# A change to a kernel

A Trainium2 kernel in raw Bass. Each change is traced through the code before it is run; then its result is given, and at the end why.

## The inputs

From the reference program:

~~~python
D_MODEL = 1024
BATCH = 1
SEQ = 512
DEPTH = 2
DEC_BATCH = 8
DEC_SEQ = 1
PAST_LEN = 1024
PAGE_SIZE = 128
DN_HEADS = 4
DN_DK = 128
DN_DV = 128
DN_CONV = 4
DN_CHUNK = 64
DA_HEADS = 4
DA_DH = 64
DA_DV = 2 * DA_DH
FFN_DIM = ((8 * D_MODEL // 3 + 127) // 128) * 128
PLE_DIM = 256
Q_BLOCK = 128
RMS_EPS = 1e-6
DN_QK = DN_HEADS * DN_DK
DN_V = DN_HEADS * DN_DV
DN_CONV_CH = 2 * DN_QK + DN_V
DA_QK = DA_HEADS * 2 * DA_DH
DA_V = DA_HEADS * DA_DV
IN_WIDTHS = (DN_CONV_CH, DN_V, DN_HEADS, DN_HEADS, DA_QK, DA_QK, DA_V, D_MODEL, D_MODEL)
D_IN = DN_CONV_CH + DN_V + 2 * DN_HEADS + 2 * DA_QK + DA_V + 2 * D_MODEL
kernel_name = "hybrid_deltanet_diffattn_macaron_step"
~~~

The reference program's inputs, by name, type and shape:

~~~text
x_prompt: float32 [1, 512, 1024]
x_sample: float32 [8, 1, 1024]
cache_k: float32 [2, 80, 128, 4, 128]
cache_v: float32 [2, 80, 128, 4, 128]
state_delta: float32 [2, 8, 4, 128, 128]
state_conv: float32 [2, 8, 3, 1536]
page_table: int32 [8, 8]
p_prompt: float32 [2, 1, 512, 256]
p_sample: float32 [2, 8, 1, 256]
norm_ffn1: float32 [2, 1024]
ffn1_w1: float32 [2, 1024, 2816]
ffn1_w3: float32 [2, 1024, 2816]
ffn1_w2: float32 [2, 2816, 1024]
norm_mix: float32 [2, 1024]
w_in: float32 [2, 1024, 5640]
dn_conv_w: float32 [2, 4, 1536]
dn_a_log: float32 [2, 4]
dn_dt_bias: float32 [2, 4]
dn_norm: float32 [2, 128]
da_lambda_q1: float32 [2, 64]
da_lambda_k1: float32 [2, 64]
da_lambda_q2: float32 [2, 64]
da_lambda_k2: float32 [2, 64]
da_norm: float32 [2, 128]
w_a: float32 [2, 512, 1024]
w_b: float32 [2, 512, 1024]
w_o: float32 [2, 1024, 1024]
norm_ffn2: float32 [2, 1024]
ffn2_w1: float32 [2, 1024, 2816]
ffn2_w3: float32 [2, 1024, 2816]
ffn2_w2: float32 [2, 2816, 1024]
norm_ple: float32 [2, 1024]
w_ple_gate: float32 [2, 1024, 1024]
w_ple: float32 [2, 256, 1024]
norm_final: float32 [1024]
~~~

## The kernel

This version passes the check below. Parts that the changes do not touch are left out, as marked.

~~~python
import math
from contextlib import ExitStack
import numpy as np
import concourse.bass as bass
from concourse import mybir
ALU = mybir.AluOpType
ACT = mybir.ActivationFunctionType
AXX = mybir.AxisListType.X
F32 = mybir.dt.float32
R32 = mybir.dt.float32r
I32 = mybir.dt.int32
P = 128
D = 1024
KD = D // P
SEQ = 512
NSEQ = 8
T = SEQ + NSEQ
HT = T // 2
DEPTH = 2
H = 4
# ... lines 21 to 35 left out
U_CONV, U_Z, U_Q, U_K, U_V, NU = 0, 12, 16, 20, 24, 28
# ... lines 37 to 44 left out
LV = 6
# ... lines 46 to 49 left out
M_CMAT = M_BIAS + PAST
M_OWN = M_CMAT + NSEQ * H
# ... lines 52 to 55 left out
NCM = M_SM + 4
# ... lines 57 to 105 left out
        self.sem, self.steps, self.iters, self.bias, self.count = sem, steps, iters, bias, 0
    def at(self, step, layer, i=0):
        n = len(self.steps)
        return layer * (self.iters * n) + i * n + (self.bias + self.steps.index(step) + 1)
    def on(self, step, layer):
        self.count = self.count + 1
        assert self.at(step, layer) == self.bias + self.count, (step, layer, self.count)
        return self.sem
# ... lines 114 to 116 left out
def hybrid_trunk(nc, A, O):
    ctx = ExitStack()
    with ctx:
        base = [(nc.sbuf_base + 31) // 32 * 32]
        def at(name, shape, dt, offset):
            return nc.alloc_sbuf_tensor_at(name, shape, dt, offset=offset)
# ... lines 123 to 152 left out
        pt_at = top.at
# ... lines 154 to 157 left out
        tb_at = top.at
# ... lines 159 to 166 left out
        U = mix.sb("U", [P, NU, T])
        cm_at = mix.at
        CM = mix.sb("CM", [P, NCM])
# ... lines 170 to 185 left out
        qa = mix.sb("qa", [P, H, 32])
        ownx = mix.sb("ownx", [P, NSEQ])
        own, mxs, nms, eo, ls, cf = (mix.sb(n, [P, 1]) for n in ("own", "mxs", "nms", "eo", "ls", "cf"))
# ... lines 189 to 218 left out
        S, Sd, vn = hr.sb("S", [P, 2, H, P]), hr.sb("Sd", [P, H, P]), hr.sb("vn", [P, 2, 2 * P])
        assert hr.at <= raw_at
        aT = at("aT", [P, 4, SEQ], F32, pt_at)
        assert tmp_at + size([P, 2, T]) >= pt_at + 8192
        st = (st0, st1)
        Lx, Lb = (at(n, [P, SEQ], F32, tmp_at + 2048 * m) for m, n in enumerate(("Lx", "Lb")))
# ... lines 225 to 234 stand in the diff
        Mh = at("Mh", [P, KD, T], R32, g_at + 8 * T * 4)
        sg = at("sg", [P, 2, KD, T], F32, cm_at)
        Ml = at("Ml", [P, KD, T], R32, cm_at)
# ... lines 238 to 246 left out
        ps = ctx.enter_context(nc.psum_tensor("ps", [P, 8, 512], F32))
# ... lines 248 to 250 left out
        def sem(name):
            return ctx.enter_context(nc.semaphore(name))
# ... lines 253 to 281 left out
        def track(name, steps, iters=1, bias=0):
            return Track(sem(name), steps.split(), iters, bias)
        levels = range(1, LV)
        loads = sem("loads")
        x_load = [sem(f"x_load{n}") for n in range(4)]
        start_dve, start_act = sem("start_dve"), sem("start_act")
        y_ready = sem("y_ready")
        cv_ready = sem("cv_ready")
        cv_done = sem("cv_done")
        cm_load, ba_load, sc_load = sem("cm_load"), sem("ba_load"), sem("sc_load")
        tail_out, s_out, kv_out, st_out = (sem(n) for n in ("tail_out", "s_out", "kv_out", "st_out"))
        st_load, p_load = [sem("st_load0"), sem("st_load1")], sem("p_load")
        k_load = [sem(f"k_load{n}") for n in range(4)]
        t_pe = track("t_pe", "ba tok gcum sab")
        t_dve = track("t_dve", "csam ba bt ax g kdx sexp sab")
        t_act = track("t_act", "csam w beta softplus decays asam")
        t_pool = track("t_pool", "w")
        l_act = track("l_act", "sq0 sq1 rt0 rt1", 4)
        l_pe = track("l_pe", "sum0 sum1", 4)
        l_dve = track("l_dve", "n0 n1", 4)
        def per(steps, *of):
# ... lines 303 to 309 stand in the diff
                      + " ".join(f"w{l}0 w{l}1 u{l}0 u{l}1" for l in levels) + " o0 o1 o2 o3")
        d_pool = track("d_pool", " ".join(f"m{l}0 m{l}1" for l in range(LV)))
# ... lines 312 to 318 stand in the diff
        NI = 4 * H
        def item(i):
            return f"{i // 4}{i % 4}"
        def stage(i, turned, tok, now, out):
            return ((f" {out}{(i - 6) // 4}" if i >= 6 and i % 4 == 2 else "") + (f" {turned}{item(i - 2)}" if i > 1 else "")
                    + (f" {tok}{i // 4}" if i < NI and i % 4 == 1 and i > 1 else "") + (f" {now}{item(i)}" if i < NI else ""))
        a_pe = track("a_pe", "vt0" + "".join(stage(i, "at", "vt", "score", "out") for i in range(NI + 2)) + " out3")
        a_dve = track("a_dve", " ".join((f"attn{item(i - 1)} " if i else "") + (f"max{item(i)}" if i < NI else "") for i in range(NI + 1)))
        a_act = track("a_act", "vt0" + "".join(stage(i, "at", "vt", "exp", "out") for i in range(NI + 2)) + " out3")
        n_act = track("n_act", " ".join(f"rt{k - 1} sq{k} yh{k - 1}" if k else "sq0" for k in range(8)) + " rt7 yh7")
        n_pe = track("n_pe", " ".join(f"sum{k}" for k in range(8)))
        n_dve = track("n_dve", " ".join(f"y{k} yl{k}" for k in range(8)))
        g_act = track("g_act", " ".join(f"s{n}" for n in range(8)) + " h0 h1 h2 h3")
        g_dve = track("g_dve", "m0 l0 m1 l1 m2 l2 m3 l3")
        p_act = track("p_act", "hi")
        p_dve = track("p_dve", "lo")
        e_act = track("e_act", "s", 4)
        e_dve = track("e_dve", "x", 4)
        block = ctx.enter_context(nc.Block())
        def cache_pages(sp_, cache, L, t):
            s, half = (t % NSEQ, t // NSEQ) if t < 16 else ((t - 16) // 2, t % 2)
            for g in range(4):
                pg = sp_.value_load(pages[0:1, s * NPAGE + half * 4 + g:s * NPAGE + half * 4 + g + 1],
                                    min_val=0, max_val=A["cache_v"].shape[1] - 1)
                sp_.dma_start(kb[t % 4][:, g, :], cache[L, bass.ds(pg, 1)].rearrange("o p c -> p (o c)")
# ... lines 344 to 347 left out
        def _(sp_):
            def load(L, n, p, src, cols=2048):
                sp_.wait_ge(split_done, L * NB + (n + 1))
                half = cols // 2
                for a0 in (0, half):
                    sp_.dma_start(raw[:, p, a0:a0 + half], src[:, a0:a0 + half]).then_inc(raw_ready[p], 16)
            def dyn(w, L, i):
                return w[L, bass.ds(i, 1)].rearrange("o p c -> p (o c)")
# ... lines 356 to 366 left out
                sp_.dma_start(st[b][:, :, :], A["state_delta"][L, 4 * b:4 * b + 4].rearrange("s h k v -> k s h v")
                              ).then_inc(st_load[b], 16)
            def state_store(L, b):
                sp_.wait_ge(s_dve.sem, s_dve.at(f"o{b}3", L))
                sp_.dma_start(O["delta_sample"][L, 4 * b:4 * b + 4].rearrange("s h k v -> k s h v"), st[b][:, :, :]
                              ).then_inc(st_out, 16)
            for n in range(4):
                sp_.dma_start(X[:, 2 * n:2 * n + 2, :], A["x"][:, 2 * n:2 * n + 2, :]).then_inc(x_load[n], 16)
                if n == 0:
                    sp_.dma_start(par[:, :], A["par"][:, 0:G_LAM]).then_inc(loads, 16)
                    sp_.dma_start(CC[:, :], A["const_core"]).then_inc(loads, 16)
# ... lines 378 to 381 left out
            for L in range(DEPTH):
# ... lines 383 to 385 left out
                sp_.dma_start(CM[:, :], A["const_mix"]).then_inc(cm_load, 16)
# ... lines 387 to 391 left out
                sp_.dma_start(O["conv_tail"][L], rawtail[:, :, :]).then_inc(tail_out, 16)
                sp_.dma_start(O["conv_old"][L], scin[:, :, 8:24]).then_inc(tail_out, 16)
                seq(L, B_IN + 10, B_IN + 14)
                sp_.wait_ge(evac, L * NE + 42 + FREE)
                sp_.dma_start(O["kv"][L], U[:, U_K:U_K + 2 * H, :]).then_inc(kv_out, 16)
# ... lines 397 to 403 left out
                for t in range(2, 4):
                    cache_pages(sp_, A["cache_k"], L, t)
# ... lines 406 to 412 stand in the diff
                    cache_pages(sp_, A["cache_v"], L, t)
                    if t == 19:
                        state_store(L, 1)
                    if t == 23:
                        sp_.wait_ge(st_out, L * 32 + 32)
                        load(L, B_GATE, 0, A["w_gate"][L, 0])
                sp_.wait_ge(d_dve.sem, d_dve.at("s7", L))
                for b in range(2):
                    sp_.dma_start(O["delta_prompt"][L, 0, b:H:2].rearrange("h k v -> k h v"), Sfin[:, 2 * b:2 * b + 2, :]
                                  ).then_inc(s_out, 16)
# ... lines 423 to 437 left out
                if L + 1 < DEPTH:
# ... lines 439 to 442 left out
                sp_.dma_start(O["y"][:, 2 * n:2 * n + 2, :], yT[:, 2 * n:2 * n + 2, :]).then_inc(outs, 16)
            sp_.wait_ge(outs, 64)
            sp_.wait_ge(tail_out, DEPTH * 32)
            sp_.wait_ge(s_out, DEPTH * 32)
            sp_.wait_ge(kv_out, DEPTH * 16)
            sp_.wait_ge(st_out, DEPTH * 32)
        def eq(x):
            return x.unsqueeze(2).broadcast_to([x.shape[0], x.shape[1], P])
        def heads(x):
            return x.unsqueeze(1).broadcast_to([P, H, P])
        def bank4(b):
# ... lines 454 to 466 left out
        def rows(o):
            return CM[:, o:o + CH].unsqueeze(1).broadcast_to([P, 2 * H, CH])
# ... lines 469 to 474 left out
        def _(pe):
            def product(slot, cols, ks, ms, rh, rl, bank, starts=True, stops=True, before=None, k0=0, at=0, done=block_done):
                for k in range(ks):
                    if before:
                        before(k)
                    for m in range(ms):
                        o = at + k * cols + m * P
                        h, l = whi[:, slot, o:o + P], wlo[:, slot, o:o + P]
                        for n, (w, x) in enumerate(((h, rh), (h, rl), (l, rh))):
                            for c in range(2):
                                last = nc.tensor.matmul(ps[:, bank + 2 * m + c, 0:HT], w,
                                                        x[:, k0 + k, c * HT:(c + 1) * HT],
# ... lines 487 to 495 left out
            def block8(L, n, u, p, nj, k=KD, rh=Hh, rl=Hl, first=False, k0=0):
# ... lines 497 to 500 left out
                product(p, 256, k, 2, rh, rl, 4 * p, before=h_wait(L, nj) if first else None, k0=k0)
# ... lines 502 to 551 left out
            for L in range(DEPTH):
# ... lines 553 to 603 left out
                def decay(G):
                    pe.wait_ge(d_dve.sem, d_dve.at(f"z{G}", L))
                    if G:
                        pe.wait_ge(d_act.sem, d_act.at("l0", L))
                    else:
                        pe.wait_ge(l_act.sem, l_act.at("rt1", L, 3))
                    nc.tensor.matmul(ps[:, 4, :], CM[:, M_GT:M_GT + P], Zx[:, :], start=True, stop=True).then_inc(d_pe.on(f"e{G}", L), 1)
                def grams(G):
                    if G:
                        pe.wait_ge(d_dve.sem, d_dve.at("nt0", L))
# ... lines 614 to 622 left out
                def expand(G, b):
                    if G or b:
                        pe.wait_ge(d_act.sem, d_act.at("x00" if b and not G else f"x{G}0" if b else "x01", L))
# ... lines 626 to 630 left out
                def tokens(p):
# ... lines 632 to 634 left out
                    else:
                        pe.wait_ge(d_dve.sem, d_dve.at(f"kd{p - 2}", L))
                        pe.wait_ge(d_act.sem, d_act.at(f"vt{p - 2}", L))
# ... lines 638 to 649 left out
                def invert_first(G):
                    pe.wait_ge(d_pool.sem, d_pool.at(f"m0{G}", L))
                    if G:
                        pe.wait_ge(d_dve.sem, d_dve.at("kd3", L))
                        pe.wait_ge(d_act.sem, d_act.at("vt2", L))
                    else:
                        pe.wait_ge(d_act.sem, d_act.at("x11", L))
                        pe.wait_ge(d_dve.sem, d_dve.at("nt1", L))
# ... lines 658 to 662 left out
                    cells(TB[G], n0, lambda r, c: CM[r, M_I64:M_I64 + CH], False, False).then_inc(d_pe.on(f"t0{G}", L), 1)
                def invert_low(l, G):
                    pe.wait_ge(d_pool.sem, d_pool.at(f"m{l}{G}", L))
                    pe.wait_ge(d_dve.sem, d_dve.at(f"t{l - 1}{G}", L))
                    if l > 1:
                        pe.wait_ge(d_act.sem, d_act.at(f"w{l - 1}{G}", L))
                    cells(WB[G], NTl[:, G, l % 2, :], lambda r, c: Tm[r, G, c], True, True).then_inc(d_pe.on(f"w{l}{G}", L), 1)
                def invert(l, G):
                    pe.wait_ge(d_act.sem, d_act.at(f"w{l}{G}", L))
                    pe.wait_ge(d_act.sem, d_act.at(f"u{l - 1}{G}", L))
                    if l < LV - 1:
                        cells(TB[G], Ui[:, G, :], lambda r, c: W[r, G, c], False, l == LV - 2).then_inc(d_pe.on(f"t{l}{G}", L), 1)
                    cells(UB[G], W[:, G, :], lambda r, c: Ui[r, G, c], False, l == LV - 1).then_inc(d_pe.on(f"u{l}{G}", L), 1)
                def kcd(G):
                    pe.wait_ge(d_act.sem, d_act.at(f"u5{G}", L))
                    for x in range(4):
                        for h in range(H):
                            b = h % 2
                            last = nc.tensor.matmul(ps[:, (TB, WB)[b][G], cell(x, h)], Ke[part(b), 2 * G + x // 2, wide(x % 2, h)],
                                                    Ui[part(b), G, cell(x, h)], start=True, stop=True)
                    last.then_inc(d_pe.on(f"kc{G}", L), 1)
                def state_read(b):
# ... lines 685 to 687 left out
                    else:
                        pe.wait_ge(s_dve.sem, s_dve.at("cols", L))
                        pe.wait_ge(d_act.sem, d_act.at("vt3", L))
# ... lines 691 to 697 left out
                    last.then_inc(s_pe.on(f"r{b}", L), 1)
                def state_turn(b):
                    pe.wait_ge(s_dve.sem, s_dve.at(f"u{b}", L))
                    tr(ps[0:16, 3, 64:192], bk[:, 4 * b:4 * b + 4, :].rearrange("p s h -> p (s h)"))
                    tr(ps[0:16, 3, 192:320], ucol[:, :, :].rearrange("p s h -> p (s h)")).then_inc(s_pe.on(f"t{b}", L), 1)
                def state_outer(b, s):
                    pe.wait_ge(s_dve.sem, s_dve.at(f"o{b}{s - 1}" if s else f"m{b}", L))
                    nc.tensor.matmul(ps[:, 3, :], bkm[:, s, :], Uz[:, :, :].rearrange("p h c -> p (h c)"), start=True, stop=True
# ... lines 706 to 719 stand in the diff
                                                start=s == 0, stop=s == NSEQ - 1)
                    last.then_inc(q_pe.on(f"k{t}", L), 1)
                def probs():
                    pe.wait_ge(q_dve.sem, q_dve.at("c", L))
                    pe.wait_ge(d_dve.sem, d_dve.at("kc0", L))
                    for g in range(NPAGE):
                        nc.tensor.matmul(ps[:, 7, 32 * g:32 * g + 32], Es[:, g * P:(g + 1) * P], Cm[:, :], start=True, stop=True)
                    nc.tensor.matmul(ps[:, 7, 256:288], ones, Co[:, :], start=True, stop=True).then_inc(q_pe.on("p", L), 1)
                def value(j):
                    s, half = j // 2, j % 2
                    cache_ready(pe, L, 16 + j)
                    if j == 0:
                        pe.wait_ge(q_dve.sem, q_dve.at("pz", L))
                        pe.wait_ge(s_dve.sem, s_dve.at("o13", L))
                    for g in range(4):
                        last = nc.tensor.matmul(ps[32 * g:32 * g + 32, 3, :], Pz[:, 4 * half + g, 32 * s:32 * s + 32], kb[j % 4][:, g, :],
                                                start=j == 0, stop=j == 15)
                    last.then_inc(q_pe.on(f"v{j}", L), 1)
                def sample_out():
                    pe.wait_ge(q_act.sem, q_act.at("os", L))
                    for h in range(H):
                        last = nc.tensor.matmul(ps[:, 3, h * NSEQ:(h + 1) * NSEQ], Osb[:, h * P:(h + 1) * P],
                                                CM[:, M_SEL + h * NSEQ:M_SEL + (h + 1) * NSEQ], start=True, stop=True)
                    last.then_inc(q_pe.on("so", L), 1)
                def att_tok(h):
                    if h:
                        pe.wait_ge(a_act.sem, a_act.at(f"at{h - 1}3", L))
                    else:
                        pe.wait_ge(q_dve.sem, q_dve.at("max", L))
                    for t in range(4):
                        last = tr(ps[:, 6, t * P:(t + 1) * P], U[:, U_V + h, t * P:(t + 1) * P])
                    last.then_inc(a_pe.on(f"vt{h}", L), 1)
                def att_scores(h, q):
# ... lines 753 to 755 left out
                    else:
                        pe.wait_ge(d_dve.sem, d_dve.at("kc0", L))
# ... lines 758 to 768 left out
                def att_out(h):
# ... lines 770 to 772 left out
                    else:
                        pe.wait_ge(q_dve.sem, q_dve.at("pz", L))
# ... lines 775 to 778 left out
                def scan_new(n):
                    G, x = n // 4, n % 4
                    if n:
                        pe.wait_ge(d_dve.sem, d_dve.at(f"s{n - 1}", L))
                    else:
                        pe.wait_ge(d_dve.sem, d_dve.at("kc1", L))
                        pe.wait_ge(d_act.sem, d_act.at("u51", L))
                    for a in range(2):
# ... lines 787 to 790 left out
                        if n:
                            for h in (2 * a, 2 * a + 1):
                                last = nc.tensor.matmul(ps[part(h % 2), 0, wide(0, h)], U[:, 4 + h, CH * n:CH * (n + 1)],
                                                        S[:, n % 2, turn(h), :], start=False, stop=True)
                    last.then_inc(d_pe.on(f"vn{n}", L), 1)
                def scan_state(n):
                    pe.wait_ge(d_dve.sem, d_dve.at(f"vn{n}", L))
                    if n % 2 == 0 and n:
                        pe.wait_ge(d_act.sem, d_act.at(f"o{n // 2 - 1}", L))
                    for h in range(H):
                        b = part(h % 2)
                        last = nc.tensor.matmul(ps[:, 1 + h % 2, wide(0, h)], Kd[b, n // 2, wide(n % 2, h)], vn[b, n % 2, wide(0, h)],
                                                start=True, stop=True)
                    last.then_inc(d_pe.on(f"ds{n}", L), 1)
                def scan_out(n):
# ... lines 806 to 808 left out
                    for a in range(2):
                        if n:
                            for h in (2 * a, 2 * a + 1):
                                nc.tensor.matmul(out(h), S[:, n % 2, turn(h), :], U[:, h, CH * n:CH * (n + 1)], start=True, stop=False)
                        for h in (2 * a, 2 * a + 1):
                            b = part(h % 2)
                            last = nc.tensor.matmul(out(h), vn[b, n % 2, wide(0, h)], attnT[b, G, cell(x, h)], start=n == 0, stop=True)
# ... lines 816 to 825 left out
                grams(1)
                expand(1, 0)
# ... lines 828 to 865 stand in the diff
                        att_out((i - 6) // 4)
                    if i > 1:
                        att_tr(*divmod(i - 2, 4))
                    if i < NI:
# ... lines 870 to 873 left out
                    if i > 1 and i % 2 == 0 and i <= NI:
                        scan_out(i // 2 - 1)
                    if i < NI:
# ... lines 877 to 889 stand in the diff
                pe.wait_ge(d_act.sem, d_act.at("o3", L))
                def head_sum(k):
# ... lines 892 to 900 left out
                def gate_mid(j):
                    head_sum(j)
                    if j == 0:
                        pe.wait_ge(q_dve.sem, q_dve.at("o", L))
# ... lines 905 to 908 left out
                for i in range(4):
                    n, u = B_GATE + 8 + i, 52 + 2 * i
                    split_ready(L, n)
                    for j in range(2):
# ... lines 913 to 915 left out
                        product(n % 2, 256, 4, 2, Yh, Yl, 4 * j, k0=4 * j, at=1024 * j, done=block_done if j else a_done)
# ... lines 917 to 957 left out
        def _(act):
# ... lines 959 to 1006 left out
            for L in range(DEPTH):
# ... lines 1008 to 1016 left out
                A_(U[:, 0:NCONV, SEQ:T], csam[:, :, :], ACT.Silu).then_inc(t_act.on("csam", L), 1)
                act.wait_ge(ba_load, L * 16 + 16)
                A_(wbah[:, :, :], wba[:, :, :], ACT.Copy).then_inc(t_act.on("w", L), 1)
                def l2_squares(i):
                    for p in range(2):
                        if i:
                            act.wait_ge(l_pe.sem, l_pe.at(f"sum{p}", L, i - 1))
                        A_(tb[:, p, :], U[:, i + 4 * p, :], ACT.Square).then_inc(l_act.sem, 1)
# ... lines 1025 to 1061 left out
                def decay(G):
                    act.wait_ge(d_pe.sem, d_pe.at(f"e{G}", L))
                    if G:
                        act.wait_ge(d_dve.sem, d_dve.at("nt0", L))
                    else:
                        act.wait_ge(l_dve.sem, l_dve.at("n1", L, 3))
                    A_(Lx[:, :], ps[:, 4, :], ACT.Exp).then_inc(d_act.on(f"l{G}", L), 1)
                def expand(G, b):
                    act.wait_ge(d_pe.sem, d_pe.at(f"x{G}{b}", L))
                    if G or b:
                        act.wait_ge(d_dve.sem, d_dve.at("qd00" if b and not G else f"qd{G}0" if b else "qd01", L))
                    A_(Eb[:, :], ps[:, 7, :], ACT.Exp).then_inc(d_act.on(f"x{G}{b}", L), 1)
                def values(p):
                    act.wait_ge(d_pe.sem, d_pe.at(f"vt{p}", L))
                    A_(Vt[:, p, :], ps[:, 1 + 2 * (p % 2), :], ACT.Copy).then_inc(d_act.on(f"vt{p}", L), 1)
                def first(G):
                    act.wait_ge(d_pe.sem, d_pe.at(f"u0{G}", L))
                    A_(Ui[:, G, :], ps[:, UB[G], :], ACT.Copy).then_inc(d_act.on(f"u0{G}", L), 1)
                def level_w(l, G):
                    act.wait_ge(d_pe.sem, d_pe.at(f"w{l}{G}", L))
                    A_(W[:, G, :], ps[:, WB[G], :], ACT.Copy).then_inc(d_act.on(f"w{l}{G}", L), 1)
                def level_u(l, G):
                    act.wait_ge(d_pe.sem, d_pe.at(f"u{l}{G}", L))
                    A_(Ui[:, G, :], ps[:, UB[G], :], ACT.Copy).then_inc(d_act.on(f"u{l}{G}", L), 1)
# ... lines 1086 to 1101 left out
                def att_out(h):
                    act.wait_ge(a_pe.sem, a_pe.at(f"out{h}", L))
                    A_(U[:, U_Q + h, 0:SEQ], ps[:, 7, :], ACT.Copy).then_inc(a_act.on(f"out{h}", L), 1)
                def scan_out(p):
                    act.wait_ge(d_pe.sem, d_pe.at(f"o{p}", L))
                    A_(U[:, 8:12, p * P:(p + 1) * P].rearrange("p (a r) c -> p r a c", r=2),
                       ps[:, 1:3, 256:512].rearrange("p r (a c) -> p r a c", a=2), ACT.Copy).then_inc(d_act.on(f"o{p}", L), 1)
# ... lines 1109 to 1127 left out
                act.wait_ge(q_dve.sem, q_dve.at("max", L))
                A_(Es[:, :], Es[:, :], ACT.Exp, scale=SCALE, bias=nms[:, 0:1], accum_out=ls[:, 0:1])
                A_(eo[:, :], own[:, :], ACT.Exp, scale=SCALE, bias=nms[:, 0:1]).then_inc(q_act.on("exp", L), 1)
                act.wait_ge(q_pe.sem, q_pe.at("k15", L))
                att_tok(0)
                act.wait_ge(d_pe.sem, d_pe.at("kc1", L))
                for i in range(NI + 2):
# ... lines 1135 to 1149 left out
                    else:
                        normal(6)
                        normal(7)
                        act.wait_ge(q_pe.sem, q_pe.at("v12", L))
                        hi(L, B_GATE, 0, 26)
                att_out(H - 1)
                act.wait_ge(q_pe.sem, q_pe.at("v15", L))
# ... lines 1157 to 1159 left out
                def head_square(k):
                    if k > 1:
                        act.wait_ge(n_pe.sem, n_pe.at(f"sum{k - 2}", L))
                    if k == 4:
                        act.wait_ge(q_dve.sem, q_dve.at("o", L))
                    A_(tb[:, k % 2, :], U[:, 8 + k if k < 4 else U_Q + k - 4, :], ACT.Square).then_inc(n_act.on(f"sq{k}", L), 1)
# ... lines 1166 to 1172 left out
                def head_high(k):
                    act.wait_ge(n_dve.sem, n_dve.at(f"y{k}", L))
                    A_(Yh[:, k, :], U[:, 8 + k if k < 4 else U_Q + k - 4, :], ACT.Copy).then_inc(n_act.on(f"yh{k}", L), 1)
# ... lines 1176 to 1195 left out
                for i in range(4):
# ... lines 1197 to 1200 left out
                    if i == 3 and L + 1 < DEPTH:
# ... lines 1202 to 1206 left out
                if L + 1 < DEPTH:
# ... lines 1208 to 1211 left out
        def _(pool):
# ... lines 1213 to 1231 left out
            for L in range(DEPTH):
                ffn(L, 0, 0)
                blocks(L, 24, 7, cols=11 * P)
                blocks(L, 38, 4)
# ... lines 1236 to 1241 stand in the diff
                        if l > 1:
                            pool.wait_ge(d_pe.sem, d_pe.at(f"w{l - 2}{G}" if l > 2 else f"t0{G}", L))
                    else:
                        pool.wait_ge(d_dve.sem, d_dve.at(f"nt{G}", L))
                    nc.gpsimd.tensor_tensor(flat(NTl[:, G, l % 2, :]), flat(NT[:, G, :]), rows(M_ML + CH * l), ALU.mult
                                            ).then_inc(d_pool.on(f"m{l}{G}", L), 1)
                def decay(b):
                    pool.wait_ge(s_pe.sem, s_pe.at(f"r{b}", L))
                    x = st[b][:, :, :].rearrange("p s (h c) -> p (s h) c", h=H)
# ... lines 1251 to 1259 stand in the diff
                decay(0)
                for l in range(2, LV):
# ... lines 1262 to 1265 left out
                pool.wait_ge(d_pe.sem, d_pe.at("w51", L))
                nc.gpsimd.memset(Pz[:, :, :], 0.0).then_inc(q_pool.on("pz", L), 1)
                pool.wait_ge(q_pe.sem, q_pe.at("v13", L))
                lo(L, B_GATE, 0)
                pool.wait_ge(q_pe.sem, q_pe.at("v15", L))
# ... lines 1271 to 1275 left out
                blocks(L, B_PLE + 2, 3 if L + 1 < DEPTH else 2)
        @block.vector
        def _(dve):
            V = nc.vector
            def TT(out, a_, b_, op):
                return V.tensor_tensor(out, a_, b_, op)
# ... lines 1282 to 1332 left out
            for L in range(DEPTH):
# ... lines 1334 to 1356 left out
                def low_u(i):
                    u = U_Q + 2 * i if i < 6 else U_Z + 2 * (i - 6)
                    for m in range(2):
# ... lines 1360 to 1363 left out
                        TT(halves(U[:, u + m, :]), pair(2 * m), halves(R[:, :]), ALU.mult).then_inc(evac if m else half_evac, 1)
# ... lines 1365 to 1432 left out
                def spread(G):
# ... lines 1434 to 1436 left out
                    TT(z, inner(g), rows(M_UPC), ALU.mult).then_inc(d_dve.on(f"z{G}", L), 1)
                def decays(G):
                    dve.wait_ge(d_act.sem, d_act.at(f"l{G}", L))
                    TT(flat(Lx[:, :]), flat(Lx[:, :]), rows(M_INC), ALU.mult)
                    dve.drain()
                    TT(flat(Lb[:, :]), flat(Lx[:, :]), inner(negb[:, 2 * G:2 * G + 2, :]), ALU.mult).then_inc(d_dve.on(f"lb{G}", L), 1)
                    dve.wait_ge(d_pe.sem, d_pe.at(f"qk{G}", L))
                    gram = ps[:, 5:7, :].rearrange("p y (z a c) -> p (y z) a c", a=2, c=CH)
                    TT(flat(attnT[:, G, :]), flat(Lx[:, :]), gram[:, :, 0], ALU.mult).then_inc(d_dve.on(f"at{G}", L), 1)
                    dve.drain()
                    TT(flat(NT[:, G, :]), flat(Lb[:, :]), gram[:, :, 1], ALU.mult).then_inc(d_dve.on(f"nt{G}", L), 1)
                def queries(G, b):
                    dve.wait_ge(d_act.sem, d_act.at(f"x{G}{b}", L))
                    q = U[:, b:4:2, 256 * G:256 * (G + 1)].rearrange("p a (x c) -> p a x c", x=4)
                    TT(q, q, grid(Eb[:, :]), ALU.mult).then_inc(d_dve.on(f"qd{G}{b}", L), 1)
                def keys(p):
                    dve.wait_ge(d_pe.sem, d_pe.at(f"kt{p}", L))
                    k = bank4(2 * (p % 2))
                    TT(Ke[:, p, :].rearrange("p (h c) -> p h c", h=H), k, col4(egn[:, p, :]), ALU.mult).then_inc(d_dve.on(f"ke{p}", L), 1)
                    TT(Kd[:, p, :].rearrange("p (h c) -> p h c", h=H), k, col4(ekd[:, p, :]), ALU.mult).then_inc(d_dve.on(f"kd{p}", L), 1)
                def level(l, G):
                    dve.wait_ge(d_pe.sem, d_pe.at(f"t{l}{G}", L))
                    V.tensor_copy(Tm[:, G, :], ps[:, TB[G], :]).then_inc(d_dve.on(f"t{l}{G}", L), 1)
                def kcd(G):
                    dve.wait_ge(d_pe.sem, d_pe.at(f"kc{G}", L))
                    for b in range(2):
                        last = V.tensor_copy(U[:, 4 + b:8:2, 256 * G:256 * (G + 1)].rearrange("p a (x c) -> p a x c", x=4),
                                             grid(ps[:, (TB, WB)[b][G], :]))
                    last.then_inc(d_dve.on(f"kc{G}", L), 1)
                def state_new(b):
                    dve.wait_ge(s_pe.sem, s_pe.at(f"r{b}", L))
# ... lines 1468 to 1478 left out
                    TT(U[:, 8:12, SEQ + 4 * b:SEQ + 4 * b + 4], ocol[:, :, :].rearrange("p s h -> p h s"), aq[:, :, 0:4], ALU.add)
                def state_rows(b):
                    dve.wait_ge(s_pe.sem, s_pe.at(f"t{b}", L))
                    TT(bkm[:, :, :], ps[0:16, 3, 64:192].unsqueeze(1).broadcast_to([16, 4, P]), col4(CM[0:16, M_SM:M_SM + 4]), ALU.mult)
                    TT(Uz[:, :, :], ps[0:16, 3, 192:320].unsqueeze(1).broadcast_to([16, H, P]), col4(CM[0:16, M_HM:M_HM + H]), ALU.mult
                       ).then_inc(s_dve.on(f"m{b}", L), 1)
                def state_add(b, s):
                    if s == 0:
                        dve.wait_ge(s_pool.sem, s_pool.at(f"a{b}", L))
                    dve.wait_ge(s_pe.sem, s_pe.at(f"o{b}{s}", L))
                    TT(st[b][:, s, :], st[b][:, s, :], ps[:, 3, :], ALU.add).then_inc(s_dve.on(f"o{b}{s}", L), 1)
                def query_mask():
                    dve.wait_ge(q_pool.sem, q_pool.at("qz", L))
                    v = qz[:, :].rearrange("p (s c) -> p s c", c=129)
                    for m in range(2):
                        r = slice(HD * m, HD * (m + 1))
                        V.tensor_copy(v[r, :, NSEQ * m:NSEQ * m + 97:32], U[r, U_Q:U_Q + H, SEQ:T].rearrange("p h s -> p s h"))
# ... lines 1496 to 1503 stand in the diff
                    dve.wait_ge(q_pe.sem, q_pe.at(f"k{8 * half + 7}", L))
                    last = TT(Es[:, half * SEQ:(half + 1) * SEQ], CM[:, M_BIAS + half * SEQ:M_BIAS + (half + 1) * SEQ], ps[:, 6, :], ALU.add)
                    if half == 0:
                        last.then_inc(q_dve.on("k0", L), 1)
                        return
                    dve.drain()
                    V.reduce_max(mxs[:, :], Es[:, :], AXX)
                    dve.drain()
                    TT(mxs[:, :], mxs[:, :], own[:, :], ALU.max)
                    dve.drain()
                    V.tensor_scalar(nms[:, :], mxs[:, :], -SCALE, None, ALU.mult).then_inc(q_dve.on("max", L), 1)
                def coefs():
                    dve.wait_ge(q_act.sem, q_act.at("exp", L))
                    TT(ls[:, :], ls[:, :], eo[:, :], ALU.add)
                    V.scalar_tensor_tensor(out=cf[:, :], in0=CM[:, M_MAP + 1:M_MAP + 2], scalar=nlam[:, 0:1],
                                           in1=CM[:, M_MAP:M_MAP + 1], op0=ALU.mult, op1=ALU.add)
                    dve.drain()
                    V.reciprocal(ls[:, :], ls[:, :])
                    dve.drain()
                    TT(cf[:, :], cf[:, :], ls[:, :], ALU.mult)
                    dve.drain()
                    V.tensor_scalar(Cm[:, :], CM[:, M_CMAT:M_CMAT + NSEQ * H], cf[:, 0:1], None, ALU.mult)
                    dve.drain()
                    V.tensor_scalar(Co[:, :], Cm[:, :], eo[:, 0:1], None, ALU.mult).then_inc(q_dve.on("c", L), 1)
                def prob_mask():
                    dve.wait_ge(q_pe.sem, q_pe.at("p", L))
                    dve.wait_ge(q_pool.sem, q_pool.at("pz", L))
                    v = Pz[:, :, :].rearrange("p g (s c) -> p g s c", c=36)
                    V.tensor_copy(v[:, :, :, 0:H], ps[:, 7, 0:256].rearrange("p (g s h) -> p g s h", g=NPAGE, s=NSEQ))
                    V.tensor_copy(po[:, :, :].rearrange("p s h -> p (s h)"), ps[:, 7, 256:288]).then_inc(q_dve.on("pz", L), 1)
# ... lines 1534 to 1558 left out
                def scan_new(n):
                    dve.wait_ge(d_pe.sem, d_pe.at(f"vn{n}", L))
                    b = beta[:, n // 2, 2 * (n % 2):2 * (n % 2) + 2]
                    TT(vn[:, n % 2, :].rearrange("p (a c) -> p a c", a=2), ps[:, 0, 0:256].rearrange("p (a c) -> p a c", a=2), col4(b), ALU.mult
                       ).then_inc(d_dve.on(f"vn{n}", L), 1)
                def scan_state(n):
                    dve.wait_ge(d_pe.sem, d_pe.at(f"ds{n}", L))
                    ds = ps[:, 1:3, 0:256].rearrange("p r (a c) -> p r a c", a=2)
                    new = (Sfin[:, :, :] if n == 7 else S[:, (n + 1) % 2, :, :]).rearrange("p (r a) c -> p r a c", r=2)
                    sd = Sd[:, :, :].rearrange("p (r a) c -> p r a c", r=2)
                    if n:
                        last = TT(new, sd, ds, ALU.add)
                    else:
                        last = V.tensor_copy(new, ds)
                    last.then_inc(d_dve.on(f"s{n}", L), 1)
                    if n < 7:
                        dve.drain()
                        TT(sd, new, dl[:, :, n + 1, :].unsqueeze(3).broadcast_to([P, 2, 2, P]), ALU.mult).then_inc(d_dve.on(f"sd{n}", L), 1)
# ... lines 1577 to 1579 left out
                V.tensor_copy(dq[:, :, :, 1], U[:, 0:4, SEQ:T].rearrange("p h s -> p s h"))
                V.tensor_copy(dq[:, :, :, 0], U[:, 4:8, SEQ:T].rearrange("p h s -> p s h"))
                V.tensor_copy(dv[:, :, :], U[:, 8:12, SEQ:T].rearrange("p h s -> p s h"))
# ... lines 1583 to 1588 stand in the diff
                low_u(7)
                spread(1)
                queries(0, 1)
                for p in range(2):
                    keys(p)
                decays(1)
                queries(1, 0)
# ... lines 1596 to 1609 stand in the diff
                        state_new(1)
                    if l < LV - 1:
                        level(l, 0)
                    if l == 1:
                        state_rows(0)
                    elif l == 2:
# ... lines 1616 to 1634 stand in the diff
                    if i < NI:
                        if i % 2:
                            scan_state(i // 2)
                        else:
                            scan_new(i // 2)
                    if i:
                        att_probs(*divmod(i - 1, 4))
# ... lines 1642 to 1649 stand in the diff
                    if m == 3:
                        dve.wait_ge(d_pe.sem, d_pe.at("o3", L))
                    V.scalar_tensor_tensor(out=Hl[:, m, :], in0=X[:, m, :], scalar=gain(L, 1, m), in1=Hh[:, m, :].bitcast(F32),
                                           op0=ALU.mult, op1=ALU.subtract).then_inc(hl_done, 1)
                dve.wait_ge(q_pe.sem, q_pe.at("so", L))
                TT(aq[:, :, :], U[:, U_V:U_V + 4, SEQ:T], po[:, :, :].rearrange("p s h -> p h s"), ALU.mult)
                dve.drain()
                TT(U[:, U_Q:U_Q + 4, SEQ:T], aq[:, :, :], ps[:, 3, 0:32].rearrange("p (h s) -> p h s", h=H), ALU.add
                   ).then_inc(q_dve.on("o", L), 1)
                dve.wait_ge(kv_out, L * 16 + 16)
                dve.wait_ge(tail_out, L * 32 + 32)
                dve.wait_ge(s_out, L * 32 + 32)
                dve.wait_ge(st_out, L * 32 + 32)
                def gate_half(j, m):
                    if m:
                        done(L, B_GATE + j)
                    else:
                        dve.wait_ge(half_done, L * 16 + (9 + j))
                    TT(halves(sg[:, j % 2, 2 * (j // 2) + m, :]), pair(2 * m), halves(R[:, :]), ALU.mult
                       ).then_inc(evac if m else half_evac, 1)
                def head_norm(k):
                    y = U[:, 8 + k if k < 4 else U_Q + k - 4, :]
# ... lines 1672 to 1676 left out
                    if k < 4:
                        dve.drain()
                        last = TT(y, y, U[:, U_Z + k, :], ALU.mult)
                    last.then_inc(n_dve.on(f"y{k}", L), 1)
                def head_low(k):
                    y = U[:, 8 + k if k < 4 else U_Q + k - 4, :]
# ... lines 1683 to 1825 left out
~~~

## The check

Each version is built for the chip and then run in the instruction-level simulator with its race detector on. The run must end, and the outputs must be finite and agree with the reference within bounds. A version can fail by a data race, a semaphore race, a deadlock, NaN or inf, wrong values, a read of memory that it has not written, or a refusal by the build. The simulator fills memory that was never written with NaN and refuses most reads of bytes that still belong to an earlier tile.

## Change 1, to the kernel above

~~~diff
--- before.py
+++ after.py
@@ -225,10 +225,10 @@
         Zx, Eb = (at(n, [P, SEQ], F32, tb_at + 2048 * m) for m, n in enumerate(("Zx", "Eb")))
         Es = at("Es", [P, PAST], F32, tmp_at)
         Osb = at("Osb", [P, SEQ], F32, scr_at + 13312)
-        qz = at("qz", [P, NSEQ * 129], F32, tb_at)
+        qz = at("qz", [P, NSEQ * 129], F32, pt_at)
         vtok = at("vtok", [P, 2, SEQ], F32, tb_at)
-        bkm = at("bkm", [16, 4, P], F32, pt_at)
-        Uz = at("Uz", [16, H, P], F32, pt_at + 2048)
+        bkm = at("bkm", [16, 4, P], F32, tb_at)
+        Uz = at("Uz", [16, H, P], F32, tb_at + 2048)
         kb = [at(f"kb{n}", [P, 4, SEQ], F32, o) for n, o in enumerate((whi_at, wlo_at, whi_at + 8192, wlo_at + 8192))]
         Yh = at("Yh", [P, KD, T], R32, g_at)
         Yl = at("Yl", [P, KD, T], R32, g_at + U_K * T * 4)
@@ -303,7 +303,7 @@
             return " ".join(f"{n}{g}" for g in of for n in steps.split())
         lv = " ".join(f"w{l}0 w{l}1 t{l}0 u{l}0 t{l}1 u{l}1" for l in levels[:-1])
         d_pe = track("d_pe", "e0 qk0 x00 x01 kt0 vt0 kt1 vt1 e1 qk1 x10 x11 kt2 vt2 kt3 vt3 u00 t00 u01 t01 "
-                     + lv + " w50 w51 u50 kc0 u51 kc1 vn0 ds0 " + " ".join(f"vn{n}" + (f" o{n // 2 - 1}" if n % 2 == 0 else "") + f" ds{n}" for n in range(1, 8)) + " o3")
+                     + lv + " w50 w51 u50 u51 kc0 kc1 vn0 ds0 " + " ".join(f"vn{n}" + (f" o{n // 2 - 1}" if n % 2 == 0 else "") + f" ds{n}" for n in range(1, 8)) + " o3")
         d_dve = track("d_dve", "z0 lb0 at0 nt0 qd00 z1 qd01 ke0 kd0 ke1 kd1 lb1 at1 nt1 qd10 qd11 ke2 kd2 ke3 kd3 t00 t01 "
                       + " ".join(f"t{l}0 t{l}1" for l in levels[:-1]) + " kc0 kc1 " + " ".join(f"vn{n} s{n} sd{n}" for n in range(7)) + " vn7 s7")
         d_act = track("d_act", "l0 x00 x01 vt0 vt1 l1 x10 x11 vt2 vt3 u00 u01 "
@@ -312,7 +312,7 @@
         s_pe = track("s_pe", " ".join(f"r{b} t{b} o{b}0 o{b}1 o{b}2 o{b}3" for b in range(2)))
         s_dve = track("s_dve", "cols " + " ".join(f"u{b} m{b} o{b}0 o{b}1 o{b}2 o{b}3" for b in range(2)))
         s_pool = track("s_pool", "a0 a1")
-        q_pe = track("q_pe", "own " + " ".join(f"k{j}" for j in range(16)) + " p " + " ".join(f"v{j}" for j in range(16)) + " so")
+        q_pe = track("q_pe", " ".join(f"k{j}" for j in range(3)) + " own k3 " + " ".join(f"k{j}" for j in range(4, 16)) + " p " + " ".join(f"v{j}" for j in range(16)) + " so")
         q_dve = track("q_dve", "qz own k0 max c pz o")
         q_act = track("q_act", "exp os")
         q_pool = track("q_pool", "qz pz")
@@ -406,7 +406,7 @@
                 for t in range(4, 16):
                     sp_.wait_ge(q_pe.sem, q_pe.at(f"k{t - 4}", L))
                     cache_pages(sp_, A["cache_k"], L, t)
-                    if t == 12:
+                    if t == 15:
                         state_store(L, 0)
                 for t in range(16, 32):
                     sp_.wait_ge(q_pe.sem, q_pe.at(f"k{t - 4}" if t < 20 else f"v{t - 20}", L))
@@ -706,14 +706,18 @@
                                      ).then_inc(s_pe.on(f"o{b}{s}", L), 1)
                 def own_score():
                     pe.wait_ge(q_dve.sem, q_dve.at("qz", L))
+                    pe.wait_ge(d_act.sem, d_act.at("vt3", L))
                     for h in range(H):
-                        last = nc.tensor.matmul(ps[32 * h:32 * h + 32, 6, 0:NSEQ], qa[:, h, :], U[:, U_K + h, SEQ:T], start=True, stop=True)
+                        last = nc.tensor.matmul(ps[32 * h:32 * h + 32, 3, 320:320 + NSEQ], qa[:, h, :], U[:, U_K + h, SEQ:T], start=True, stop=True)
                     last.then_inc(q_pe.on("own", L), 1)
                 def key(t):
                     s, half = t % NSEQ, t // NSEQ
                     cache_ready(pe, L, t)
-                    if s == 0:
-                        pe.wait_ge(q_dve.sem, q_dve.at("k0" if half else "own", L))
+                    if s == 0 and half:
+                        pe.wait_ge(q_dve.sem, q_dve.at("k0", L))
+                    elif s == 0:
+                        pe.wait_ge(q_dve.sem, q_dve.at("qz", L))
+                        pe.wait_ge(d_dve.sem, d_dve.at("nt1", L))
                     for h in range(H):
                         last = nc.tensor.matmul(ps[32 * h:32 * h + 32, 6, :].rearrange("p (g k) -> p g k", g=4),
                                                 qz[:, s * P + 32 * h:s * P + 32 * h + 32], kb[t % 4][:, :, h * P:(h + 1) * P],
@@ -828,38 +832,44 @@
                 expand(1, 1)
                 tokens(2)
                 tokens(3)
+                key(0)
+                key(1)
                 invert_first(0)
+                key(2)
+                own_score()
                 state_read(0)
+                key(3)
                 invert_first(1)
-                own_score()
                 for l in levels:
                     b = l // 4
                     invert_low(l, 0)
-                    key(3 * l - 3)
+                    if l < LV - 1:
+                        key(3 * l + 1)
+                    else:
+                        state_outer(1, 1)
                     invert_low(l, 1)
                     if l == 1:
                         state_turn(0)
                     elif l == 4:
                         state_turn(1)
-                    else:
-                        state_outer(b, (1, 3)[l - 2] if l < 4 else 1)
-                    key(3 * l - 2)
+                    elif l < 4:
+                        state_outer(0, (1, 3)[l - 2])
+                    if l < LV - 1:
+                        key(3 * l + 2)
                     invert(l, 0)
-                    key(3 * l - 1)
-                    if l == LV - 1:
-                        kcd(0)
+                    if l < LV - 1:
+                        key(3 * l + 3)
                     if l in (1, 4):
                         state_outer(b, 0)
                     elif l == 2:
                         state_outer(0, 2)
                     elif l == 3:
                         state_read(1)
-                    else:
-                        state_outer(1, 2)
                     invert(l, 1)
-                key(15)
+                state_outer(1, 2)
+                kcd(0)
+                state_outer(1, 3)
                 kcd(1)
-                state_outer(1, 3)
                 att_tok(0)
                 for i in range(NI + 2):
                     if i >= 6 and i % 4 == 2:
@@ -877,13 +887,10 @@
                         if i > 1 and i % 4 == 1:
                             att_tok(i // 4)
                         att_scores(*divmod(i, 4))
-                    if i == 1:
+                    if i == 0:
                         probs()
-                    if 4 <= i < NI:
-                        value(i - 4)
-                    elif i >= NI:
-                        value(2 * i - 20)
-                        value(2 * i - 19)
+                    elif i > 1:
+                        value(i - 2)
                 att_out(H - 1)
                 sample_out()
                 pe.wait_ge(d_dve.sem, d_dve.at("s7", L))
@@ -1236,6 +1243,8 @@
                 pool.wait_ge(t_act.sem, t_act.at("w", L))
                 nc.gpsimd.tensor_tensor(wbal[:, :, :], wba[:, :, :], wbah[:, :, :].bitcast(F32), ALU.subtract
                                         ).then_inc(t_pool.sem, 1)
+                nc.gpsimd.memset(qz[:, :], 0.0)
+                nc.gpsimd.memset(qa[:, :, :], 0.0).then_inc(q_pool.on("qz", L), 1)
                 blocks(L, 46, 3)
                 def mask(l, G):
                     if l:
@@ -1251,9 +1260,6 @@
                     nc.gpsimd.tensor_tensor(x, x, col4(sab[:, 0, 4 * b:4 * b + 4, :].rearrange("p s h -> p (s h)"))
                                             .broadcast_to([P, 4 * H, P]), ALU.mult).then_inc(s_pool.on(f"a{b}", L), 1)
                 mask(0, 0)
-                pool.wait_ge(d_dve.sem, d_dve.at("qd11", L))
-                nc.gpsimd.memset(qz[:, :], 0.0)
-                nc.gpsimd.memset(qa[:, :, :], 0.0).then_inc(q_pool.on("qz", L), 1)
                 mask(0, 1)
                 mask(1, 0)
                 mask(1, 1)
@@ -1496,8 +1502,8 @@
                         last = V.tensor_copy(qa[r, :, NSEQ * m:NSEQ * (m + 1)], U[r, U_Q:U_Q + H, SEQ:T])
                     last.then_inc(q_dve.on("qz", L), 1)
                 def own_sum():
-                    dve.wait_ge(q_pe.sem, q_pe.at("own", L))
-                    TT(ownx[:, :], CM[:, M_OWN:M_OWN + NSEQ], ps[:, 6, 0:NSEQ], ALU.mult)
+                    dve.wait_ge(s_pe.sem, s_pe.at("r0", L))
+                    TT(ownx[:, :], CM[:, M_OWN:M_OWN + NSEQ], ps[:, 3, 320:320 + NSEQ], ALU.mult)
                     dve.drain()
                     V.reduce_sum(own[:, :], ownx[:, :], AXX).then_inc(q_dve.on("own", L), 1)
                 def scores(half):
@@ -1583,6 +1589,7 @@
                 dve.drain()
                 TT(bk[:, :, :], dq[:, :, :, 0], sab[:, 1, :, :], ALU.mult)
                 TT(qk[:, :, :], dq[:, :, :, 0], dq[:, :, :, 1], ALU.mult).then_inc(s_dve.on("cols", L), 1)
+                query_mask()
                 low_u(6)
                 decays(0)
                 queries(0, 0)
@@ -1596,14 +1603,14 @@
                 queries(1, 1)
                 for p in range(2, 4):
                     keys(p)
-                query_mask()
                 level(0, 0)
+                level(0, 1)
                 own_sum()
-                level(0, 1)
                 state_new(0)
                 for l in levels:
                     if l == 2:
                         state_add(0, 0)
+                        scores(0)
                     elif l == 3:
                         state_add(0, 2)
                     elif l == 4:
@@ -1616,19 +1623,18 @@
                         state_add(0, 1)
                     elif l == 3:
                         state_add(0, 3)
-                        scores(0)
                     elif l == 4:
                         state_rows(1)
-                    else:
-                        state_add(1, 0)
-                        state_add(1, 1)
-                        kcd(0)
                     if l < LV - 1:
                         level(l, 1)
+                state_add(1, 0)
+                state_add(1, 1)
+                scores(1)
                 state_add(1, 2)
-                scores(1)
+                kcd(0)
+                state_add(1, 3)
                 kcd(1)
-                state_add(1, 3)
+                coefs()
                 dve.wait_ge(st_out, L * 32 + 16)
                 dve.wait_ge(d_pe.sem, d_pe.at("u51", L))
                 for i in range(NI + 1):
@@ -1642,8 +1648,6 @@
                     if i < NI:
                         att_max(*divmod(i, 4))
                     if i == 0:
-                        coefs()
-                    elif i == 2:
                         prob_mask()
                 for m in range(KD):
                     dve.wait_ge(hg_done, L * KD + m + 1)
~~~

### Trace

1. Hunks in order.
- Overlays: `qz` moves from tb_at to pt_at; `bkm`, `Uz` move from pt_at to tb_at.
- Track `d_pe`: the tail becomes `u50 u51 kc0 kc1`. Track `q_pe`: `k0 k1 k2 own k3 ...`.
- Sync: `state_store(L, 0)` at t == 15, not 12.
- `own_score`: bank 3 columns 320:328, new wait `vt3`. `key(0)`: waits `qz` and `nt1`.
- PE: keys, state steps and kcd reordered; probs at i == 0; value(i-2).
- Pool: qz/qa memsets move up and lose the `qd11` wait.
- DVE: `own_sum` waits `r0` and reads bank 3; `query_mask`, `scores`, `kcd`, `coefs` and `prob_mask` are moved.

2. PE order against the tracks. Before the levels: key 0, 1, invert_first(0), key 2, own, r0, key 3, invert_first(1). That is `k0 k1 k2 own k3`. Level l issues 3l+1, 3l+2, 3l+3: l=1 gives 4, 5, 6; l=2 gives 7, 8, 9; l=4 gives 13, 14, 15; l=5 gives none. s_pe: r0; t0, o00 (l=1); o01, o02 (l=2); o03, r1 (l=3); t1, o10 (l=4); o11 (l=5); o12, o13 after. d_pe at l=5: w50, w51, u50, u51, then kc0, kc1. Every count agrees.

3. DVE order. q_dve: query_mask, own_sum, scores(0), scores(1), coefs, prob_mask give `qz own k0 max c pz`. d_dve: t00, t01 with own_sum after both, levels, kc0, kc1. s_dve: cols, u0, m0, o00 to o03, u1, m1, o10 to o13. `state_add(1, 3)` between kcd(0) and kcd(1) is on another track. q_pool remains qz then pz. The asserts in `on` hold.

4. Does scores(0) at l == 2 lock DVE against PE? It waits k7, issued after invert_low(2,0), whose DVE need is t10 from l=1. PE then needs t11 and o00; both precede scores(0) on DVE. key(8) waits `k0`, which scores(0) supplies. No cycle.
At l=1 PE state_turn(0) needs u0, issued before the DVE loop. DVE level(1,0) needs t10, issued before state_outer(0,0), which needs m0 from state_rows(0) just after that level. Clear.

5. Levels 3 to 5. state_outer(0,3) needs o02, done before DVE level(3,0). state_turn(1) needs u1 from state_new(1), whose r1 comes at l=3. state_outer(1,0) needs m1, which follows level(4,0); t40 is issued earlier on PE. At l=5 state_outer(1,1) needs o10: DVE has no further level step there and reaches state_add(1,0) after t41. DVE add(1,1) takes o11, scores(1) takes k15 already issued, PE outer(1,2) takes o11, and outer(1,3) takes o12, produced before DVE kcd(0). DVE kcd(0) needs PE kc0, before outer(1,3) in PE order. No ring.

6. Sync queue. At t=15 it waits k11, loads page set 15, then waits o03. Keys 12 to 15 no longer depend on that store. t=16 waits k12; PE needs that load only at value(0). DVE waits `st_out, L * 32 + 16` before attention, and the first store needs only o03. At t=19 it waits k15 and then o13, which DVE issues before that wait. t=20 waits v0.

7. Attention. coefs waits `exp`, which ACT issues after `max`, before its own kc1 wait. probs at i=0 needs c and kc0, both ahead of the DVE loop. DVE i=0 ends with prob_mask needing p, issued in PE i=0; its scan_new(0) and att_max(0,0) use PE work of the same trip, while PE asks for vn0 only at a later step. value(0) at i=2, value(6) at i=8, value(15) at i=17: sixteen steps in order. v12 now falls at i=14, earlier than before, so ACT's `v12` and Pool's `v13` still guard kb0 and kb1. att_out(0) at i=6 waits `pz` for bank 7.

8. Bank 3. The last earlier user in view is the `vt3` copy; own_score waits for it. state_read(0) then writes bank 3, so could DVE's own read collide? own_sum waits `r0`; matmuls complete in program order, so r0 covers own too. The next bank 3 write, state_turn(0), waits `u0`, issued by state_new(0) after own_sum. State_read(0)'s start may clear bits, but the Trainium skill's PSUM page says bits, not data, are cleared, so columns 320:328 survive. Turns end at column 320.

9. Bank 6. The gram pair occupies banks 5 and 6; its last reader is the NT product, which increments `nt1`; key(0) waits it. own_score no longer writes there, so k0's accumulation runs undisturbed to k7. att_tok(0) waits `max`.

10. tb_at. Zx is last read by PE x11, Eb by DVE qd11. DVE writes bkm and Uz in state_rows(0), behind the drains of state_new(0) and after t0, which follows x11 on PE. ACT's att_tok body is left out; its copy consumes `vt0`, which PE issues after state_outer(1,3). If that body waits on vt0, as reading the PE result requires, bkm and Uz are finished.

11. pt_at. qz needs 8 x 129 x 4 = 4128 bytes, the former overlay 4096. The assert gives only tmp_at >= pt_at + 8192 - 4160 = pt_at + 4032, so 32 spilled bytes are conceivable; the allocation lines are left out. Highest column read is 7*128+96+32 = 1024, so only the memset touches the spare 32 bytes. aT shares pt_at: its first write follows at00 at i=2, long after k15, and probs read Es at i=0.

12. Earlier memset. Does it hit a live user of pt_at or qa? Printed waits are t_act `w`, which follows csam on ACT. The printed normalisation uses tb; the printed low_u and gate_half use R. Uses of pt_at in the left-out convolution lines cannot be excluded. On the next layer aT's reads finished in attention, far behind the FFN chain. query_mask reads U_Q, U_Q+3 filled by low_u(0) and (1), before low_u(6); it waits for Pool's `qz`, so it writes on zeroed bytes. qa is read only by own_score.

13. Dropped `qd11`. mask(0,1) still waits `nt1`; mask(1,G) writes NTl slot 1, where the old wait also stood ahead. NTl's placement is not printed; no printed reader of that slot is exposed. Es at tmp_at overlays Lx and Lb, both finished with in decays(1) before scores(0) on DVE. memset on Pool into SBUF and matmul into 32-row slices of bank 3 are legal forms.

14. Weighing. No count, ring, bank or printed overlay fails. The riskiest new access is the early qz memset at pt_at, ordered by `pool.wait_ge(t_act.sem, t_act.at("w", L))`; its remaining danger, a data race, rests on unseen lines. The relocated own read is closed by `dve.wait_ge(s_pe.sem, s_pe.at("r0", L))`. The forecast is a pass.

Verdict before the run: it passes the check (chance of passing: 76 in 100).

### Result

The version failed with a semaphore race.

~~~text
SemaphoreRace: DVE (I-19944) waits for semaphore $144 st_out >= 16, which can be met by SP (I-1212) (incremented it to 16) and also by SP (I-1442) (incremented it to 32): on hardware the wait may pass after either.
~~~

## Trying a fix

In layer 0, DVE's `dve.wait_ge(st_out, L * 32 + 16)` counts the SP DMA of `state_store(L, 0)`, which raises `st_out` to 16. The DMA of `state_store(L, 1)` raises it to 32. The second store waits `o13`, which DVE issues before its `st_out` wait, so it follows neither that wait nor the first store's increment. Moving the first store from t == 12 to t == 15 set this off: loads 13 to 15 no longer follow it, so the `k15` wait at t == 19 likely lost the ordering it had carried through their completions. The repair must put the second increment after the first store's completion. A wait on SP before `state_store(L, 1)` does so directly and keeps t == 15.

~~~diff
--- before.py
+++ after.py
@@ -413,4 +413,5 @@
                     cache_pages(sp_, A["cache_v"], L, t)
                     if t == 19:
+                        sp_.wait_ge(st_out, L * 32 + 16)
                         state_store(L, 1)
                     if t == 23:
~~~

SP now issues the second store only after `st_out` holds the first store's full 16, so its increment follows those that DVE counts. In layer 1 the same holds for 48 and 64. The first store needs only `o03`, far earlier, so no ring arises and no count changes. The remaining risk is a second fault hidden by this one, above all the early `qz` memset at `pt_at` or `vtok` over `Uz`, whose neighbours are partly left out. Chance of passing: 77 in 100.

The patched version passed the check.

The pass confirms that no `SemaphoreRace` remains and that no second fault shows in the check; the patched version was not run on a chip. The patch cures the fault and keeps t == 15. It gives up the overlap of the two stores, and SP's later page loads queue behind the added wait. Issuing store 0 at t == 14, so that load 15 follows it, is another place to mend, untested. The section above says that the repair must put the second increment after the first store's completion; that is stricter than needed, since a second increment ordered after DVE's own `st_out` wait would be safe too. The ordering through load completions remains a guess about the checker.

## Why change 1 failed

The deciding rule comes from the Trainium skill's DMA page: two DMAs in flight must not share a semaphore whose partial count is waited for. Engines that have finished both stores can fill the count while another has not finished store 0, so on a chip the wait could pass early. The placement of `st0`, and so what the wait guards, is not in the printed lines.

What likely protected the lines before the change is on the same page: an increment lands after every earlier write of its SDMA engine, and 128-partition copies use all 16 engines. The body of `cache_ready`, which ties key 15 to its load, is left out, and the checker's own model is not printed.

The trace in hindsight. Step 6 went wrong. It had the moved store, its o03 wait and the second store at t = 19, yet tested them for deadlock only and assumed that the value 16 meant store 0. Asking which load behind k15 was issued after store 0 gives none at t = 15, and loads 13, 14 and 15 at t = 12. Step 14 carried the gap into its pass. Step 6 also says "Keys 12 to 15 no longer depend on that store", but key 12 never did: at t = 12 its pages were loaded before the store, so only keys 13 to 15 were freed.

Step 11 miscounted: 4128 - 4032 is 96 bytes, not 32, so the printed assert alone would also admit an overlap of columns 1008 to 1023, which keys read. The patched version keeps this layout and passed. Step 10's "no longer covers o13" is false too: before the change `state_outer(1,3)` already followed `key(15)` on PE. Step 10's `vt0` conclusion is unaffected.

To carry over. When a DMA is moved among others on its queue and shares with a later DMA a semaphore whose partial count is waited for, check that a wait before the later one still proves the earlier one landed, including proof that came through loads issued in between, or that the later one is issued only after the wait that counts the earlier one.
